# A change to a kernel

A Trainium2 kernel in raw Bass. Each change is traced through the code before it is run; then its result is given, and at the end why.

## The inputs

From the reference program:

~~~python
D_MODEL = 1024
BATCH = 1
SEQ = 512
DEPTH = 2
GRID_W = 64
CTX_LEN = 256
HEAD_DIM = 64
N_MIXERS = 4
GROUP_HEADS = D_MODEL // (N_MIXERS * HEAD_DIM)
GROUP_WIDTH = GROUP_HEADS * HEAD_DIM
KV_HEADS = GROUP_HEADS // 2
KV_WIDTH = KV_HEADS * HEAD_DIM
Q_BLOCK = 128
WINDOW = 128
ROPE_THETA = 10000.0
GLA_DK = HEAD_DIM // 2
GLA_KW = GROUP_HEADS * GLA_DK
GLA_GATE_RANK = 16
GLA_GATE_TAU = 16.0
GLA_CHUNK = 64
MLSTM_CHUNK = 64
D_FF = 4 * D_MODEL
N_MOD = 6
EPS = 1e-6
NEG = -1e30
IN_SPLITS = (GROUP_WIDTH, KV_WIDTH, KV_WIDTH,
             GROUP_WIDTH, KV_WIDTH, KV_WIDTH,
             GLA_KW, GLA_KW, GROUP_WIDTH, GROUP_WIDTH, 2 * GLA_GATE_RANK,
             GROUP_WIDTH, GROUP_WIDTH, GROUP_WIDTH, GROUP_WIDTH,
             2 * GROUP_HEADS, 2 * GROUP_HEADS)
IN_WIDTH = sum(IN_SPLITS)
kernel_name = 'hybrid_parallel_heads_dit_block'
_drawn_inputs = setup_inputs
def setup_inputs(seed: int = 0) -> dict:
    key = jax.random.key(seed)
    ks = jax.random.split(key, 24)
    f32 = jnp.float32
    nrm = lambda k, shape, s: jax.random.normal(k, shape, f32) * s
    D = D_MODEL
    return {
        'x': nrm(ks[0], (BATCH, SEQ, D), 1.0),
        'c': nrm(ks[1], (BATCH, D), 1.0),
        'ctx': nrm(ks[2], (BATCH, CTX_LEN, D), 1.0),
        'c_ctx': nrm(ks[3], (D,), 1.0),
        'w_mod': nrm(ks[4], (DEPTH, D, N_MOD * D), 0.5 * D ** -0.5),
        'b_mod': nrm(ks[5], (DEPTH, N_MOD * D), 0.02),
        'g_norm1': 1.0 + nrm(ks[6], (DEPTH, D), 0.02),
        'g_norm2': 1.0 + nrm(ks[7], (DEPTH, D), 0.02),
        'w_in': nrm(ks[8], (DEPTH, D, IN_WIDTH), D ** -0.5),
        'g_q_a': 1.0 + nrm(ks[9], (DEPTH, HEAD_DIM), 0.02),
        'g_k_a': 1.0 + nrm(ks[10], (DEPTH, HEAD_DIM), 0.02),
        'g_q_b': 1.0 + nrm(ks[11], (DEPTH, HEAD_DIM), 0.02),
        'g_k_b': 1.0 + nrm(ks[12], (DEPTH, HEAD_DIM), 0.02),
        'sink_b': nrm(ks[13], (DEPTH, GROUP_HEADS), 0.5),
        'w_gla_gate': nrm(ks[14], (DEPTH, 2, GLA_GATE_RANK, GLA_KW), GLA_GATE_RANK ** -0.5),
        'b_gla_gate': nrm(ks[15], (DEPTH, 2, GLA_KW), 0.1),
        'g_gla_out': 1.0 + nrm(ks[16], (DEPTH, HEAD_DIM), 0.02),
        'b_mlstm_i': nrm(ks[17], (DEPTH, 2, GROUP_HEADS), 0.1),
        'b_mlstm_f': 3.0 + nrm(ks[18], (DEPTH, 2, GROUP_HEADS), 0.5),
        'g_mlstm_out': 1.0 + nrm(ks[19], (DEPTH, HEAD_DIM), 0.02),
        'w_out': nrm(ks[20], (DEPTH, D, D), D ** -0.5),
        'w_mlp1': nrm(ks[21], (DEPTH, D, D_FF), D ** -0.5),
        'w_mlp2': nrm(ks[22], (DEPTH, D_FF, D), D_FF ** -0.5),
    }
def setup_inputs(seed=0):
    import zlib
    import numpy as np
    out = dict(_drawn_inputs(seed))
    spreads = {}
    factors = {'g_norm1': 6.718,
     'g_norm2': 4.381,
     'g_q_a': 8.0,
     'g_k_a': 8.0,
     'g_q_b': 8.0,
     'g_k_b': 8.0,
     'sink_b': 8.0,
     'b_gla_gate': 8.0,
     'g_gla_out': 8.0,
     'b_mlstm_i': 64.0,
     'g_mlstm_out': 64.0}
    for name, (base, spread) in spreads.items():
        noise = np.random.default_rng([zlib.crc32(name.encode()), seed]).standard_normal(out[name].shape)
        drawn = base * np.exp(spread * noise) if base else spread * noise
        out[name] = __import__('jax').numpy.asarray(drawn.astype(out[name].dtype))
    for name, factor in factors.items():
        out[name] = (out[name] * factor).astype(out[name].dtype)
    return out
~~~

## The kernel

This version passes the check below. Parts that the changes do not touch are left out, as marked.

~~~python
import numpy as np
import concourse.bass as bass
from concourse import mybir
F32 = mybir.dt.float32
F32R = mybir.dt.float32r
BF16 = mybir.dt.bfloat16
U8 = mybir.dt.uint8
ALU = mybir.AluOpType
ACT = mybir.ActivationFunctionType
AX_X = mybir.AxisListType.X
P = 128
D_MODEL = 1024
SEQ = 512
# ... lines 14 to 17 left out
HD = 64
KD = D_MODEL // P
TILES = T // P
LAT_TILES = SEQ // P
GLA_DK = 32
GATE_RANK = 16
GLA_TAU = 16.0
ROPE_THETA = 10000.0
EPS = 1e-6
BIG = 1e30
N_MOD = 6
WC = 256
MOD_SLOTS = N_MOD * D_MODEL // WC
IN_SLOTS = 12
OUT_SLOTS = D_MODEL // WC
QUARTERS = 4
BLOCKS = 4
PROJ = IN_SLOTS + OUT_SLOTS
LAYER_SLOTS = PROJ + QUARTERS * 2 * BLOCKS
PHASES = 14
FIRST_MODS = 8
FEATS = 13
G_OF = (0, 0, 1, 2, 2, 3)
MOD_AT = ((0, 0), (0, 1), (1, 0), (2, 0), (2, 1), (3, 0), (3, 1), (4, 0))
IN_MODS = len(MOD_AT)
OUT_MODS = (8, 0)
Q_MODS = 2
# ... lines 45 to 52 stand in the diff
B_TILES = ("21", "11", "12", "22")
Y_PHASES = (1, 2, 5)
FRESH = (0, 1, 2)
PAST_SUMS = (1, 4, 5)
LAST_OF_X = {8: (0, 0), 11: (1, 1), 12: (0, 1), 13: (1, 0)}
PREP_AT = 41
OUT_PARTS = ((0, 4), (4, 7), (7, 8))
LOW_PARTS = 4
KEEP_PARTS = 3
FEAT_OF = {(0, 0): 6, (0, 1): 7, (1, 0): 12, (3, 0): 10, (3, 1): 11, (4, 0): 8, (4, 1): 9,
           (6, 0): 0, (6, 1): 1, (7, 0): 2, (7, 1): 3, (8, 0): 4, (8, 1): 5}
GROUPS = [(s, m) for s in range(IN_SLOTS) for m in range(2) if (s, m) != (1, 1)]
VC_SLOT, VD_SLOT, VAB_SLOT, R_SLOT = 2, 5, 9, 10
LEVELS_AT = 22
IN_BANK = (4, 5, 6, 7, 6)
GATE_U = 4
Q_FEATS = (0, 1, 3, 4, 6, 8, 9)
ORDER = ((4, 5, 0, 1, 2, 3), (5, 4, 3, 2, 1, 0))
LEVELS = (64, 32, 16, 8, 4, 2, 1)
C_IDENT, C_BLOCK, C_SWAP = 0, P, 2 * P
C_COS = 3 * P
C_SIN = C_COS + SEQ
C_SEL = C_SIN + SEQ
C_HM = C_SEL + 8
C_KEEP = C_HM + 8
C_LEVEL = C_KEEP
C_LEFT = C_LEVEL + 8 * P
# ... lines 80 to 109 left out
def build(nc, x_in, ctx_in, w_big, w_mod, vecs, consts, gla_gate, rows, out):
    def place(name, off, shape, dt=F32):
        return nc.alloc_sbuf_tensor_at(name, [P] + list(shape), dt, offset=off)
# ... lines 113 to 121 left out
    raw = [keep(f"raw{r}", [KD, WC]) for r in range(2)]
# ... lines 123 to 166 left out
    TB = T * 4
    RH = cur[0]
    RS = RH + KD * TB
    RU = RS + KD * TB
    RV = RU + 16 * TB
    END = RV + 6 * 260 * 4 + 6 * 256 * 4 + 6 * 512 * 4
    assert END <= nc.sbuf_usable_end, (END, nc.sbuf_usable_end)
    h_hi = place("h_hi", RH, [KD, T], F32R)
    h_lo = place("h_lo", RS, [KD, T], F32R)
    yT_ab = place("yT_ab", RH, [4, T])
    y_d = place("y_d", RH + 4 * TB, [TILES, 256])
    SLOT = KD * WC * 4
    xin = [place(f"xin{j}", RU + j * D_MODEL * 4, [D_MODEL]) for j in range(TILES)]
    first_at = [RS, RS + 2 * SLOT, RU + 3 * SLOT, RU + 5 * SLOT, RS + SLOT, RH + 2 * SLOT, RU + 4 * SLOT, w_lo_at + SLOT]
    first_mod = [place(f"first_mod{j}", a, [KD, WC]) for j, a in enumerate(first_at)]
    cload = place("cload", RU, [C_ALL - C_KEEP])
    mod_b = place("mod_b", RU + SLOT, [KD, WC])
    vin = place("vin", RH, [P])
    vin1 = place("vin1", RH + P * 4, [P])
    mod_rows = place("mod_rows", RV + 6 * T * 4, [4 * WC])
    sqx = [place(f"sqx{j}", RV + j * D_MODEL * 4, [KD, P]) for j in range(2)]
    xout = place("xout", RH, [LAT_TILES, D_MODEL])
    tmp = [place(f"tmp{i}", RV + i * TB, [T]) for i in range(8)]
# ... lines 190 to 196 left out
    vd1 = place("vd1", RV, [TILES, 4, 65])
    sig_r = place("sig_r", SPARE, [3, 256])
    vc = place("vc", RV + 6 * 260 * 4, [TILES, 256])
    ro = place("ro", RV + 6 * 516 * 4, [TILES, 512])
    yT_hi = place("yT_hi", RU, [KD, T], F32R)
    yT_lo = place("yT_lo", RU + KD * TB, [KD, T], F32R)
    h_mlp = place("h_mlp", RH, [KD, T])
# ... lines 204 to 206 left out
    op_at = (RU + KD * TB, RU + KD * TB + 2 * OPB, RV + OPB)
    op_hi = [place(f"op_hi{r}", a, [4, HALF], F32R) for r, a in enumerate(op_at)]
    op_lo = [place(f"op_lo{r}", a + OPB, [4, HALF], F32R) for r, a in enumerate(op_at)]
    op_t = [place(f"op_t{r}", a + OPB, [4, HALF]) for r, a in enumerate(op_at)]
    t2b = place("t2b", RV, [4, HALF])
    row_cm = place("row_cm", RV + 3 * OPB, [D_MODEL])
    sqt = [hid[:, 2 * i:2 * i + 2, HALF:T] for i in range(2)]
    sqa = [hid[:, 2 * i:2 * i + 2, 0:HALF] for i in range(2)]
    raw_m = place("raw_m", RS, [KD, WC])
    raw21 = place("raw21", RS + SLOT, [KD, WC])
    raw22 = place("raw22", RS + 2 * SLOT, [KD, WC])
    mlp_raw = {"11": raw[0], "12": raw[1], "21": raw21, "22": raw22}
    HALF1 = SEQ // 2
    OPB1 = 4 * HALF1 * 4
    HB1 = KD * SEQ * 4
    h_mlp1 = place("h_mlp1", RH, [KD, SEQ])
    hid1 = place("hid1", RU, [KD, SEQ])
    hid_hi1 = place("hid_hi1", RU + HB1, [KD, SEQ], F32R)
    hid_lo1 = place("hid_lo1", RU + 2 * HB1, [KD, SEQ], F32R)
    op1_at = (RH + HB1, RS, RV + HB1)
    op_hi1 = [place(f"op_hi1{r}", a, [4, HALF1], F32R) for r, a in enumerate(op1_at)]
    op_lo1 = [place(f"op_lo1{r}", a + OPB1, [4, HALF1], F32R) for r, a in enumerate(op1_at)]
    op_t1 = [place(f"op_t1{r}", a + OPB1, [4, HALF1]) for r, a in enumerate(op1_at)]
    t2b1 = place("t2b1", RV, [4, HALF1])
# ... lines 231 to 237 left out
    prob = [place(f"prob{i}", RS + 6 * i * TB, [2, T]) for i in range(2)]
    probT = [place(f"probT{i}", RS + (2 + 2 * i) * TB, [12, P]) for i in range(2)]
# ... lines 240 to 244 left out
    ktc = [place(f"ktc{d}", RU + d * TB, [T]) for d in range(2)]
    r1 = place("r1", RU + 4 * TB, [T])
    r2 = place("r2", RU + 5 * TB, [T])
    lsf = place("lsf", SPARE, [T])
    bb = [place(f"bb{d}", RU + (6 + d) * TB, [T]) for d in range(2)]
    eqk = [place(f"eqk{b}", RV + 6 * 516 * 4 + b * 2 * TB, [2, T]) for b in range(2)]
    sacc = place("sacc", RX, [4, T])
    snap = place("snap", RX + 4 * TB, [2, TILES, 256])
    qe = [ft[6], ft[7]]
    qdb = place("qdb", RS, [4, T])
    ktd = place("ktd", RS + 4 * TB, [TILES, 256])
    o = RU
    wb = [place(f"wb{b}", o + b * 4096, [2, 4, P]) for b in range(2)]
    o += 8192
    vw = place("vw", o, [2, 4, 65])
    o += 2080
    t1 = place("t1", o, [2, 4, 65])
    t2 = place("t2", o + 2080, [2, 4, 65])
    hh = place("hh", o + 4160, [2, 4, 64])
    cst_d = place("cst_d", o + 6208, [2, 2, 2, 65])
    dd = place("dd", o + 8288, [2, 4])
    rd = place("rd", o + 8320, [2, 4])
    assert o + 8352 <= RU + 10 * TB
    sq_c = place("sq_c", RU + 8 * TB, [TILES, 256])
    sq_d = place("sq_d", RS, [TILES, 256])
    y_c = vc
    ps = nc.alloc_psum_tensor("ps", [P, 4096], F32)
# ... lines 272 to 279 stand in the diff
        return ps[:, b * 512 + a:b * 512 + a + n]
    def heads_of(nt):
        return ps[:, 2048:4096].rearrange("p (h c) -> p h c", h=4)[:, :, 0:nt * P]
    def pair(g, a=0, n=1024):
        return bank(2 * (g % 2), a, n)
    S = {}
    def sem(name):
        if name not in S:
            S[name] = nc.alloc_semaphore(name)
        return S[name]
    def tile_landed(name):
        return sem(f"tile_landed{('11', '12', '21', '22').index(name)}")
    def cols(j, n=1):
        return slice(j * P, (j + n) * P)
    def bc(ap, n):
        return ap.unsqueeze(2).to_broadcast([ap.shape[0], ap.shape[1], n])
    def in_mod(l, s, m):
        return FIRST_MODS + MOD_AT.index((s, m)) if l == 0 and (s, m) in MOD_AT else None
    def out_mod(l, k):
        return FIRST_MODS + IN_MODS + k
    MLP_MODS = FIRST_MODS + IN_MODS + OUT_MODS[0]
    MODS_1 = MLP_MODS + QUARTERS * Q_MODS
    assert 2 * (DEPTH * MOD_SLOTS - MODS_1) == ROWS
    MODS_L1 = MOD_SLOTS - 4
    def wide(t):
        return t[:].rearrange("p k m -> p (k m)").rearrange("p (k n) -> p k n", k=4)
    def chunk(t, c_):
# ... lines 307 to 313 left out
    def slot_landed(j):
        return sem(f"slot_landed{j}")
# ... lines 316 to 330 left out
    def key_span(m, j):
# ... lines 332 to 343 left out
        return lo, list(range(k0, k1 + 1)) + [4, 5], masks
# ... lines 345 to 383 left out
    def group_of(s, m):
        return GROUPS.index((s, m))
# ... lines 386 to 395 left out
        return tile[:, 0:n].rearrange("p (n w h) -> p n w h", w=2, h=LEVELS[li - 1])[:, :, hf, :]
    def level_ref(l, li, d):
        h = LEVELS[li - 1]
        at = level_half(bb[d], l, li, d)[:, :, h - 1 if d == 0 else 0]
        return bc(at, h)
    blk = nc.Block()
    with blk:
        @blk.sync
        def _(sp):
            sp.dma_start(vin[0:V_ALL, :], vecs[0:V_ALL, :]).then_inc(sem("c_landed"), 16)
            sp.dma_start(vin1[0:LV1, :], vecs[V_ALL:V_ALL + LV1, :]).then_inc(sem("c_landed"), 16)
            sp.dma_start(cst[:], consts[:, 0:C_KEEP]).then_inc(sem("c_landed"), 16)
            for j in range(TILES):
                src = x_in[cols(j), :] if j < LAT_TILES else ctx_in[cols(j - LAT_TILES), :]
                sp.dma_start(xin[j][:], src).then_inc(sem(f"tile_landed{j}"), 16)
            mods = Tally()
            los, sums, wts = Tally(), Tally(), Tally()
            def load_mod(idx, to=raw[1]):
                if mods.term is not None or mods.n > 0:
                    sp.wait_ge(sem("mod_summed"), mods.at(0))
                sp.dma_start(to[:], idx).then_inc(sem("mod_landed"), 16)
                mods.add()
            def load_w(idx, w):
                if w == PROJ:
                    sp.wait_ge(sem("mw_lo"), 2 * PHASES * (QUARTERS - 1) + 24)
                elif w > 0:
# ... lines 422 to 432 stand in the diff
                if isinstance(i, int):
                    src = wslot(n + 2 * BLOCKS * i)
                else:
                    src = w_big[bass.ds(i[0] * (2 * BLOCKS) + n + 2 * BLOCKS * i[1], 1)].rearrange(
                        "o p (k m) -> p (o k) m", k=KD)
                sp.dma_start(mlp_raw[name][:], src).then_inc(tile_landed(name), 16)
            def wslot(n):
                return w_big[n].rearrange("p (k m) -> p k m", k=KD)
            def mslot(n):
                return w_mod[n].rearrange("p (k m) -> p k m", k=KD)
            load_w(wslot(0), 0)
            for i in range(FIRST_MODS // 2):
                for j in (i, FIRST_MODS // 2 + i):
                    sp.dma_start(first_mod[j][:], mslot(j)).then_inc(slot_landed(j), 16)
            load_mod(mslot(FIRST_MODS))
            load_w(wslot(1), 1)
            sp.wait_ge(sem("x_trans"), TILES)
            sp.dma_start(mod_b[:], mslot(FIRST_MODS + 1)).then_inc(sem(f"tile_landed{TILES - 1}"), 16)
            mods.add()
            sp.dma_start(cload[:], consts[:, C_KEEP:C_ALL]).then_inc(sem("masks_landed"), 16)
            sp.wait_ge(sem("cs_ready"), 1)
            sp.dma_start(cs_row.rearrange("o (k p) -> p (o k)", p=P), cs[:, :, 0],
                         allow_slow_non_contiguous=True).then_inc(sem("row_landed"), 16)
            for l in range(DEPTH):
                sp.dma_start(rowc[:], rows[l:l + 1, :].to_broadcast([P, rows.shape[1]])).then_inc(sem("lay_landed"), 16)
                sp.dma_start(wg[:], gla_gate[l]).then_inc(sem("lay_landed"), 16)
                w0, d0 = l * PROJ, l * LAYER_SLOTS
                for s in range(IN_SLOTS):
                    for m in range(2):
# ... lines 462 to 470 stand in the diff
                        ks = slice(s * KD // KEEP_PARTS, (s + 1) * KD // KEEP_PARTS)
                        sp.dma_start(x_keep.rearrange("p (k t) -> p k t", k=KD)[:, ks, :],
                                     xT[:, ks, :]).then_inc(sem("x_kept"), 16)
                if l == 0:
                    load_mod(mslot(out_mod(l, 0)))
                sp.wait_ge(sem("qk_ready"), 6 * (l + 1))
                sp.wait_ge(sem("x_kept"), 16 * KEEP_PARTS * (l + 1))
                sp.dma_start(xT[:], x_keep.rearrange("p (k t) -> p k t", k=KD)).then_inc(sem("x_back"), 16)
                load_w(wslot(d0 + IN_SLOTS + 2), w0 + IN_SLOTS + 2)
                if l == 0:
                    load_mod(mslot(out_mod(l, 1)))
                load_w(wslot(d0 + IN_SLOTS + 3), w0 + IN_SLOTS + 3)
                if l == DEPTH - 1:
                    def load1(name, n, q):
                        sp.dma_start(mlp_raw[name][:], wslot(d0 + PROJ + 2 * BLOCKS * q + n)).then_inc(tile_landed(name), 16)
                    def block1(name, q):
                        load1(name, ("11", "12", "21", "22").index(name), q)
                    def op_store1(P_):
                        sp.wait_ge(sem("op_lo"), OP1 + 4 + P_)
                        for x, t in enumerate((op_hi1, op_lo1)):
                            sp.dma_start(op_cache1[P_, x].rearrange("p (k t) -> p k t", k=4),
                                         t[P_ % 3][:].bitcast(F32)).then_inc(slot_landed(P_ % 3), 16)
                    def op_load1(P_, q, q_before, P_before):
                        sp.wait_ge(sem("big_done"), big1(q_before, P_before, 1))
                        for x, t in enumerate((op_hi1, op_lo1)):
# ... lines 496 to 506 stand in the diff
                            if q == 0:
                                op_store1(P_)
                            elif P_ >= 3:
                                op_load1(P_, q, q, P_ - 3)
                        more = q + 1 < QUARTERS
                        for P_ in range(4):
                            operand1(P_)
                        sp.wait_ge(sem("mw_sum"), SUM1 + 8 * q + 4)
                        load1("21", BLOCKS, q)
                        operand1(4)
                        operand1(5)
                        if q > 0:
                            operand1(6)
                        sp.wait_ge(sem("mw_lo"), lo1(q, 4, 1))
                        load1("11", BLOCKS + 1, q)
                        if q == 0:
                            operand1(6)
                        sp.wait_ge(sem("mw_lo"), lo1(q, 5, 1))
                        load1("12", BLOCKS + 2, q)
                        if more:
                            op_load1(1, q + 1, q, 4)
                        sp.wait_ge(sem("mw_lo"), lo1(q, 6, 1))
                        load1("22", BLOCKS + 3, q)
                        if more:
                            op_load1(2, q + 1, q, 5)
                            op_load1(0, q + 1, q, 6)
                            for s, name in enumerate(B_TILES):
# ... lines 534 to 549 left out
                sp.wait_ge(sem("row_landed"), 16)
                sp.dma_start(row_cm[:], cs_row.to_broadcast([P, D_MODEL])).then_inc(sem("row_landed"), 16)
                bigs = Tally()
                bigs.n = slot_done(PROJ - 1)
                def mlp_loads(i, off, first, last):
                    def mod(j):
                        if i is None:
                            load_mod(mslot(MLP_MODS + Q_MODS * off + j), raw_m)
                        else:
                            load_mod(w_mod[bass.ds(i * Q_MODS + (MLP_MODS + Q_MODS * off + j), 1)]
# ... lines 560 to 562 left out
                    def op_store(P_):
                        sp.wait_ge(sem("op_lo"), 4 + P_)
                        for x, t in enumerate((op_hi, op_lo)):
                            sp.dma_start(op_cache[P_, x].rearrange("p (k t) -> p k t", k=4),
                                         t[buf(P_)][:].bitcast(F32)).then_inc(slot_landed(buf(P_)), 16)
                    def op_load(P_, ahead=0):
                        sp.wait_ge(sem("big_done"), bigs.at(2 * op_user_before(P_) + 2 + 2 * PHASES * ahead))
                        for x, t in enumerate((op_hi, op_lo)):
                            sp.dma_start(t[buf(P_)][:].bitcast(F32),
                                         op_cache[P_, x].rearrange("p (k t) -> p k t", k=4)).then_inc(slot_landed(buf(P_)), 16)
                    def row_pair(r, ahead=0):
                        n = MODS_1 + Q_ROWS // 2 * (off + ahead - 1) + r
                        if r > 0:
                            sp.wait_ge(sem("row_done"), rows_n.at(2 * r))
                        if i is None:
                            src = mslot(n)
                        else:
                            src = w_mod[bass.ds(i * (Q_ROWS // 2) + n, 1)].rearrange("o p (k m) -> p (o k) m", k=KD)
                        sp.dma_start(raw_m[:], src).then_inc(sem("row_landed"), 16)
# ... lines 582 to 607 left out
                    if not first:
                        sp.wait_ge(sem("row_done"), rows_n.at(Q_ROWS))
# ... lines 610 to 612 left out
                        sp.wait_ge(sem("mw_sum"), sums.at(8 + 4))
                        block("21", 1, 0)
                        sp.wait_ge(sem("mw_lo"), los.at(PHASES + 10))
                        block("11", 1, 0)
                        sp.wait_ge(sem("mw_lo"), los.at(PHASES + 12))
                        block("12", 1, 0)
                        op_load(0, 1)
                        sp.wait_ge(sem("mw_lo"), los.at(PHASES + 14))
                        block("22", 1, 0)
                        op_load(1, 1)
                        sp.wait_ge(sem("mod_summed"), mods.at(0))
                        row_pair(0, 1)
                        op_load(2, 1)
                    sums.add(16)
                    los.add(2 * PHASES)
                    bigs.add(2 * PHASES)
                    if not first:
                        rows_n.add(Q_ROWS)
                rows_n = Tally()
                looped = [(sums, 16), (los, 2 * PHASES), (mods, Q_MODS), (bigs, 2 * PHASES), (rows_n, Q_ROWS)]
                mlp_loads(None, 0, True, False)
                with sp.Fori(0, QUARTERS - 2) as i:
                    for t, per in looped:
                        t.enter(i, per)
                    mlp_loads(i, 1, False, False)
                for t, per in looped:
                    t.leave(QUARTERS - 2)
# ... lines 640 to 647 stand in the diff
                sp.wait_ge(sem(done), n)
                sp.dma_start(out.rearrange("(j p) c -> p j c", p=P)[:, :, k0 * P:k1 * P],
                             xout[:, :, k0 * P:k1 * P]).then_inc(sem("out_stored"), 16)
            sp.wait_ge(sem("out_stored"), 16 * len(OUT_PARTS))
        @blk.gpsimd
        def _(gp):
            def low(n, r):
                gp.wait_ge(sem("hi_ready"), n)
                for x in range(LOW_PARTS):
                    ks = slice(x * KD // LOW_PARTS, (x + 1) * KD // LOW_PARTS)
                    ins = nc.gpsimd.tensor_tensor(w_lo[r][:, ks, :], raw[0][:, ks, :],
                                                  w_hi[r][:, ks, :].bitcast(F32), ALU.subtract)
                ins.then_inc(sem("lo_ready"), 1)
            def lows(a, b):
                with gp.Fori(0, (b - a) // 2) as i:
                    low(i * 2 + (a + 1), 0)
                    low(i * 2 + (a + 2), 1)
            c = {}
            def T_(name):
                return c.setdefault(name, Tally())
            def gla_step(l, q):
                n = n_q(l)
                def exponents(li):
                    ek = eqk[li % 2][:, 1, :]
                    tt = nc.gpsimd.tensor_tensor
                    tt(level_half(ek, l, li, 0), level_ref(l, li, 0), level_half(bb[0], l, li, 0), ALU.subtract)
# ... lines 674 to 726 left out
        def _(act):
# ... lines 728 to 732 left out
            def split_hi(w, i=None):
# ... lines 734 to 745 left out
                nc.scalar.activation(w_hi[w % 2][:], raw[0][:], ACT.Copy).then_inc(sem("hi_ready"), 1)
# ... lines 747 to 775 left out
            def rstd(at, src):
                act.wait_ge(sem("ms_ready"), T_("ms").add())
                step(nc.scalar.activation(tmp[3][:, at], src, ACT.Ln, bias=eps[:, 0:1], scale=1.0 / D_MODEL))
                nc.scalar.activation(tmp[3][:, at], tmp[3][:, at], ACT.Exp, scale=-0.5).then_inc(sem("rstd_ready"), 1)
            def norm_mlp(l, n_t, high_w):
# ... lines 781 to 784 left out
                for th in range(2):
                    at = slice(th * h, (th + 1) * h)
                    step(nc.scalar.activation(tmp[3][:, at], bank(4, th * h, h), ACT.Ln, bias=eps[:, 0:1],
                                              scale=1.0 / D_MODEL))
# ... lines 789 to 967 left out
            def in_proj(l):
                scale = {6: GLA_DK ** -0.5, 10: HD ** -0.5, 11: HD ** -0.5}
                pending = None
                for s in range(IN_SLOTS):
                    for m in range(2):
# ... lines 973 to 976 left out
                        if s > 0 and in_mod(l, s, m) is not None:
                            pending = MOD_AT.index((s, m))
# ... lines 979 to 996 left out
            def attention(l):
# ... lines 998 to 1025 left out
                for u, (m, j, p) in enumerate(pairs):
# ... lines 1027 to 1103 left out
            def mlp_quarter1(q):
                def high_a1(P_):
                    if P_ >= 3:
                        act.wait_ge(sem("big_done"), big1(0, P_ - 3, 1))
                        act.wait_ge(slot_landed(P_ % 3), op_landed1(0, P_ - 3))
# ... lines 1109 to 1115 left out
                def past_sums1(P_, c_):
# ... lines 1117 to 1125 left out
                    else:
                        act.wait_ge(sem("hid_ev"), EV1 + 6 * q + 2 * PAST_SUMS.index(P_) + c_ + 1)
# ... lines 1128 to 1158 left out
            def mlp_quarter(l, n_t, first, last, norm_next=False):
                h = n_t // 2
                def high_a(P_):
# ... lines 1162 to 1164 left out
                    if first and 0 <= u < 7:
                        act.wait_ge(slot_landed(buf(u)), 16 + 32 * (u // 3 + 1))
# ... lines 1167 to 1181 left out
                def past_sums(P_, c_):
# ... lines 1183 to 1187 left out
                    elif P_ in (1, 4, 5, 6):
                        if P_ == 6:
                            act.wait_ge(sem("big_done"), big.at(2 * P_ + c_ + 1))
                        else:
                            act.wait_ge(sem("hid_ev"), hev.at(2 * PAST_SUMS.index(P_) + c_ + 1))
# ... lines 1193 to 1230 left out
            for l in range(DEPTH):
# ... lines 1232 to 1258 left out
                if l == DEPTH - 1:
# ... lines 1260 to 1262 left out
                    for i, (k0, k1) in enumerate(OUT_PARTS[:2]):
# ... lines 1264 to 1293 left out
        def _(dve):
# ... lines 1295 to 1332 left out
            sum_n = Tally()
            def mod_out(s, i=None, src=bank(6, 0, 4)):
                dve.wait_ge(sem("mod_used"), mod_n.at(FIRST_MODS + 1))
                mod_n.add()
                if i is None and s < MODS_L1:
                    a, b = modall[:, 4 * s:4 * s + 4], lvec(0, LV_BMOD + 2 * s, 2)
                elif i is None:
                    a, b = modall[:, 4 * s:4 * s + 4], vcol[1][:, 2 * (s - MODS_L1):2 * (s - MODS_L1) + 2]
                else:
                    a = modall[:, bass.ds(i * (4 * Q_MODS) + 4 * s, 4)]
                    b = vcol[1][:, bass.ds(i * (2 * Q_MODS) + 2 * (s - MODS_L1), 2)]
                v.tensor_tensor(a.rearrange("p (m c) -> p m c", c=2), src.rearrange("p (m c) -> p m c", c=2),
                                bc(b, 2), ALU.add).then_inc(sem("mod_out"), 1)
            def mod_copy(src=bank(7, 256, WC), ahead=1):
                dve.wait_ge(sem("mod_summed"), sum_n.at(ahead))
                dve.wait_ge(sem("mod_used"), sum_n.at(FIRST_MODS))
                v.tensor_copy(mod_part[:], src).then_inc(sem("mod_copied"), 1)
                sum_n.add()
            m_first = 2 * (MODS_1 - MOD_SLOTS)
            def row_sum(w, c_, m, i=None):
                at = 2 * (MOD_SLOTS * 2 + m)
                to = modall[:, at:at + 1] if i is None else modall[:, bass.ds(i * (2 * Q_ROWS) + at, 1)]
                v.scalar_tensor_tensor(w, w, 1.0, c_, ALU.mult, ALU.mult, accum_out=to).then_inc(sem("row_done"), 1)
            def row_bias(a, b):
                dve.wait_ge(sem("row_done"), b)
                at = modt[1][:].rearrange("p (m c) -> p m c", c=2)[:, m_first + a:m_first + b, 0]
                step(v.tensor_tensor(at, at, lvec(1, LV_BMOD + m_first + a, b - a), ALU.add))
# ... lines 1360 to 1371 stand in the diff
                                ALU.add).then_inc(sem("acc_added"), 1)
            def low_w0():
                dve.wait_ge(sem("hi_ready"), 1)
                v.tensor_tensor(w_lo[0][:], raw[0][:], w_hi[0][:].bitcast(F32), ALU.subtract).then_inc(sem("lo_ready"), 1)
            def add_square(k, n_t):
                if k > 0:
                    dve.wait_ge(sem("sq_ready"), T_("sq").n + k + 1)
                    if k >= 2:
                        dve.wait_ge(sem("acc_added"), T_("acc").n + k - 1)
                    v.tensor_tensor(tmp[2][:, 0:n_t], tmp[0][:, 0:n_t] if k == 1 else tmp[2][:, 0:n_t],
                                    tmp[k % 2][:, 0:n_t], ALU.add).then_inc(sem("acc_added"), 1)
                if k == KD - 1:
                    T_("sq").add(KD)
                    T_("acc").add(KD - 1)
            def norm(l, which, n_t):
                mt = modt[l][:].rearrange("p (m c) -> p m c", c=2)
                m0 = 8 if which == 1 else 32
                first = l == 0 and which == 1
                def first_rows(j):
                    dve.wait_ge(sem("mod_used"), 2 * j + 2)
                    v.tensor_copy(mod_rows[:, j % 2 * 512:j % 2 * 512 + 512], bank(7)).then_inc(sem("mod_rows_ready"), 1)
                def first_gain(j):
                    dve.wait_ge(sem("mod_cols"), j + 1)
                    for m in (2 * j, FIRST_MODS + 2 * j):
                        ins = v.tensor_tensor(mt[:, m:m + 2, :], bank(6, 2 * m, 4).rearrange("p (m c) -> p m c", c=2),
                                              bc(lvec(0, LV_BMOD + m, 2), 2), ALU.add)
                    step(ins)
# ... lines 1399 to 1477 left out
            def gla_step(l, q):
# ... lines 1479 to 1523 left out
                elif 0 <= x < 16:
# ... lines 1525 to 1531 left out
                    if x == 3:
                        dve.wait_ge(sem("snap_ready"), 5 * (l + 1))
                        st = snap[:].rearrange("p d j (h c) -> p (d j) h c", c=64)
                        mask = hm8[:, 0:4].unsqueeze(1).unsqueeze(3).to_broadcast([P, 2 * TILES, 4, 64])
# ... lines 1536 to 1559 left out
            def gate_gain(l, which):
                nj = n_q(l) // P
                half = ro[:, 0:nj, which * 256:(which + 1) * 256]
                gain = rowc[:, 4 + 256 * which:260 + 256 * which].unsqueeze(1).to_broadcast([P, nj, 256])
# ... lines 1564 to 1587 left out
            def merge(l, li, hf):
# ... lines 1589 to 1594 left out
                v.copy_predicated(
                    sacc[:, :, j0 * P:(j0 + nt) * P].rearrange("p h (t c) -> p h t c", c=P),
                    lmask[:, li, :].unsqueeze(1).unsqueeze(1).to_broadcast([P, 4, nt, P]),
                    heads_of(nt).rearrange("p h (t c) -> p h t c", c=P)).then_inc(sem("lev_merged"), 1)
            def scans(d):
                one = ones[:, 0:1].to_broadcast([P, P])
# ... lines 1601 to 1612 left out
            def mlstm_gates(l, part):
# ... lines 1614 to 1626 left out
                elif part == 1:
# ... lines 1628 to 1630 left out
                    one = ones[64:68, 0:1].to_broadcast([4, P])
                    one1 = ones[96:100, 0:1].to_broadcast([4, P])
# ... lines 1633 to 1885 left out
            def t_sum1(n):
                if n != 2:
                    P_ = {1: 2, 3: 4, 4: 6}[n]
                    to = op_t1[P_ % 3][:]
                    if P_ >= 3:
                        dve.wait_ge(sem("big_done"), big1(0, P_ - 3, 1))
                        dve.wait_ge(slot_landed(P_ % 3), op_landed1(0, P_ - 3))
# ... lines 1893 to 1909 left out
            def s2_s4_1(q, c_):
# ... lines 1911 to 1913 left out
                v.tensor_tensor(s2, chunk(raw22, c_), chunk(raw[0], c_), ALU.subtract).then_inc(sem("mw_sum"), 1)
                dve.wait_ge(sem("mw_sum"), SUM1 + 8 * q + (5, 7)[c_])
                dve.wait_ge(sem("mw_lo"), lo1(q, 1, c_))
                at = chunk(raw[1], c_)
                v.tensor_tensor(at, at, s2, ALU.subtract).then_inc(sem("mw_sum"), 1)
            def s3_1(q, c_):
# ... lines 1920 to 1923 left out
                at = chunk(raw[0], c_)
# ... lines 1925 to 1983 left out
            def s3(n, c_):
                dve.wait_ge(tile_landed("21"), land.at(16 * (n + 1)))
                dve.wait_ge(sem("mw_lo"), los.at(PHASES * n + c_ + 1))
                at = chunk(raw[0], c_)
                v.tensor_tensor(at, at, chunk(raw21, c_), ALU.subtract).then_inc(sem("mw_sum"), 1)
            def t_sum(l, n_t, part, n, first):
# ... lines 1990 to 1992 left out
                if n != 2:
# ... lines 1994 to 1997 left out
                    if first and 0 <= u < 7:
                        dve.wait_ge(slot_landed(buf(u)), 16 + 32 * (u // 3 + 1))
# ... lines 2000 to 2041 left out
            def mlp_quarter(l, n_t, i, first, last, norm_next=False):
# ... lines 2043 to 2064 left out
                def s2_s4(part, c_):
# ... lines 2066 to 2068 left out
                    v.tensor_tensor(s2, chunk(raw22, c_), chunk(raw[0], c_), ALU.subtract).then_inc(sem("mw_sum"), 1)
                    dve.wait_ge(sem("mw_sum"), sums.at(8 * part + (5, 7)[c_]))
                    dve.wait_ge(sem("mw_lo"), los.at(PHASES * part + 2 + c_ + 1))
                    at = chunk(raw[1], c_)
# ... lines 2073 to 2085 left out
                def row_pair(r):
                    dve.wait_ge(sem("row_landed"), rowl.at(16 * (r + 1)))
                    for x in range(2):
                        m = m_first + 2 * r + x
                        if last:
                            row_sum(row_m[:, x, :], row_cm[:], m + Q_ROWS * (QUARTERS - 2))
                        else:
                            row_sum(row_m[:, x, :], row_cm[:], m, i)
                rows = bank(7, 0, WC)
                for P_ in range(PHASES):
# ... lines 2096 to 2135 left out
                    if not first and P_ in ROW_SLOTS:
                        row_pair(ROW_SLOTS.index(P_))
# ... lines 2138 to 2142 left out
                        s2_s4(part, 0)
                evict(13, 1)
                mod_result(1)
                if norm_next:
                    add_sq(7, 0, 0)
                    add_sq(8, 0, 1)
                    T_("sq").add(8)
                    T_("acc").add(6)
            for l in range(DEPTH):
                n_t = T if l == 0 else SEQ
                if l == 0:
                    for j in range(TILES):
                        tile_sum(j)
                    T_("sq").add(TILES)
                    T_("acc").add(TILES)
                norm(l, 1, T)
                in_proj(l)
                attention(l)
                stage_end()
                mlstm(l)
                stage_end()
                finish(l)
                dve.wait_ge(sem("x_back"), 16 * (l + 1))
                for k in range(2 * OUT_SLOTS):
                    if 2 <= k < OUT_MODS[l] + 2:
                        mod_copy()
                    if k == 0:
# ... lines 2170 to 2175 stand in the diff
                        for c_ in range(2):
                            if l == 0:
                                low_w(0, c_)
                                s3(0, c_)
                            else:
                                low_w1(0, 0, c_)
                                s3_1(0, c_)
                if l == 0:
                    mod_copy()
                if l == DEPTH - 1:
                    def low_second1():
                        low_a1(1)
                        low_w1(0, 1, 0)
                        low_w1(0, 1, 1)
                    ophi.n = OP1
                    norm_mlp(l, n_t, low_second1)
                    s1_1(0, 0)
                    s1_1(0, 1)
                    t_sum1(1)
                    low_w1(0, 2, 0)
                    low_w1(0, 2, 1)
                    t_sum1(2)
                    low_a1(2)
                    for q in range(QUARTERS):
                        mlp_quarter1(q)
                    continue
                def low_second():
# ... lines 2203 to 2241 left out
        def _(pe):
# ... lines 2243 to 2268 left out
            def first_rows(j):
                for x in range(2):
                    at = j + x * FIRST_MODS // 2
                    pe.wait_ge(slot_landed(at), 16)
# ... lines 2273 to 2281 left out
            def mod_rows_sum(at=7 * 512 + 256, src=raw[1]):
# ... lines 2283 to 2295 left out
            def feature_pair(g, r, mov, n_ts, ready, with_mods=False):
                for k in range(KD):
# ... lines 2298 to 2309 left out
                    for m in range(2):
                        spans = [(0, SEQ)] + ([(SEQ, T)] if n_ts[m] == T else [])
                        for q, (w, hl) in enumerate(passes(r)):
# ... lines 2313 to 2317 left out
            def feature_group(g, r, m, mov, n_t, ready=None, step=None):
                spans = [(0, SEQ)] + ([(SEQ, T)] if n_t == T else [])
                for k in range(KD):
                    if ready is not None:
                        pe.wait_ge(ready[0], ready[1] + k + 1)
                    for q, (w, hl) in enumerate(passes(r)):
# ... lines 2324 to 2332 left out
            def norm_sum(n_t, acc=tmp[2], n=KD - 1):
                pe.wait_ge(sem("acc_added"), T_("acc").add(n))
                all_ones = ones[:, 0:1].to_broadcast([P, P])
# ... lines 2336 to 2339 left out
            def gate_columns(l, q):
# ... lines 2341 to 2347 left out
                if q == 1:
                    for d in range(2):
                        for p_ in range(2):
                            for hf in range(2):
                                h = 4 * d + 2 * p_ + hf
                                a = 5 * 512 + 256 + (2 * d + p_) * TILES
                                ins = mm(ps[64 * hf:64 * hf + 64, a:a + TILES], sel[:, h:h + 1].to_broadcast([P, 64]),
# ... lines 2355 to 2454 left out
            def in_proj(l):
                h0 = T_("h").n
                pending = False
                for s in range(IN_SLOTS):
                    r = wts.n % 2
                    for m in range(2):
# ... lines 2461 to 2481 left out
                        else:
                            j0, n = token_tiles(l, s, m)
                            for j in range(j0, j0 + n):
                                for k in range(KD):
                                    for q, (w, hl) in enumerate(passes(r)):
# ... lines 2487 to 2494 left out
            def attention(l):
# ... lines 2496 to 2501 left out
                def scores(u):
# ... lines 2503 to 2506 left out
                    if masks:
                        for hb in range(2):
                            if u >= 1:
                                pe.wait_ge(sem("exp_done"), e0 + 2 * u - 1 + hb)
                            for x_, (mk, at) in enumerate(masks):
# ... lines 2512 to 2546 left out
                def values(u):
                    m, j, p = pairs[u]
                    _, keys, _ = key_span(m, j)
                    n_lat = len(keys) - 2
                    if n_lat:
                        pe.wait_ge(sem("ea_ready"), T_("ea").add())
                        pe.wait_ge(sem("eb_ready"), T_("eb").add())
                    pe.wait_ge(sem("ec_ready"), ec0 + u + 1)
                    if p == 0 and u >= 2:
                        pe.wait_ge(sem("yab_ready"), y0 + u // 2)
                    for t, kt in enumerate(keys):
                        at = (t, 8 + t) if t < n_lat else (4 + t - n_lat, 6 + t - n_lat)
                        for hb in range(2):
                            ins = mm(ps[64 * hb:64 * hb + 64, 7 * 512 + p * P:7 * 512 + p * P + P],
                                     v_ab[:, kt, m * P + 64 * hb:m * P + 64 * hb + 64], probT[u % 2][:, at[hb], :],
                                     start=(t == 0), stop=(t == len(keys) - 1))
                    ins.then_inc(sem("pv_done"), 1)
                    if p == 1:
                        jp = u // 2 % 2
                        pe.wait_ge(sem("rs_ready"), T_("rs").add())
                        for p_ in range(2):
                            for hb in range(2):
                                at = 7 * 512 + 256 + p_ * P
                                ins = mm(ps[64 * hb:64 * hb + 64, at:at + P],
                                         rs[:, jp, 2 * p_ + hb:2 * p_ + hb + 1].to_broadcast([P, 64]), ident,
                                         start=True, stop=True)
                        ins.then_inc(sem("bc_done"), 1)
                scores(0)
                for u in range(n):
                    if u + 1 < n:
                        scores(u + 1)
                    if u >= 1:
                        values(u - 1)
                    transposes(u)
                values(n - 1)
                T_("exp").add(2 * n), T_("yab").add(n // 2), T_("ec").add(n)
            def mlstm(l):
# ... lines 2584 to 2593 left out
                for s in range(TILES):
# ... lines 2595 to 2598 left out
                    for d in outs:
                        j = ORDER[d][s]
                        mk = (p_after, p_before)[d]
                        mm(bank(d), ident_b[:], mk[:].unsqueeze(1).to_broadcast([P, 4, P]), start=True, stop=False)
                        for h in range(4):
                            ins = mm(bank(d, h * P, P), sel[:, 4 * d + h:4 * d + h + 1].to_broadcast([P, P]),
# ... lines 2605 to 2649 left out
            def out_proj(l, n_t):
# ... lines 2651 to 2653 left out
                for s in range(OUT_SLOTS):
                    r = wts.n % 2
                    pe.wait_ge(sem("lo_ready"), wts.add())
                    if s == 0:
                        for k in range(KD):
# ... lines 2659 to 2665 left out
                            for m in range(2):
                                for q, (w, hl) in enumerate(passes(r)):
# ... lines 2668 to 2695 left out
            def mlp_quarter1(q):
                def product1(P_):
# ... lines 2698 to 2701 left out
                    def term(g, k):
                        for x, (w, hl) in enumerate(w3):
# ... lines 2704 to 2707 left out
                    for c_ in range(2):
# ... lines 2709 to 2722 left out
                        else:
                            if q == 0:
                                pe.wait_ge(sem("op_lo"), OP1 + 4 + P_)
                            else:
                                pe.wait_ge(slot_landed(ra), op_landed1(q, P_))
# ... lines 2728 to 2731 left out
                def part_group(s, m, kh):
# ... lines 2733 to 2735 left out
                    for k in range(4 * kh, 4 * kh + 4):
# ... lines 2737 to 2740 left out
                        for x, (w, hl) in enumerate(passes(r)):
# ... lines 2742 to 2765 left out
            def product(P_, n_t, first):
# ... lines 2767 to 2771 left out
                def term(g, k):
                    for q, (w, hl) in enumerate(w3):
# ... lines 2774 to 2777 left out
                for c_ in range(2):
# ... lines 2779 to 2796 left out
                    else:
                        if first or P_ >= 7:
                            pe.wait_ge(sem("op_lo"), oplo.at(4 + P_ if first else P_ - 6))
                        else:
                            pe.wait_ge(slot_landed(ra), opl[ra].at(32 * (P_ // 3 + 1)))
# ... lines 2802 to 2819 left out
            def half_sum(th):
                pe.wait_ge(sem("acc_added"), T_("acc").add(4 if th == 1 else 2))
                all_ones = ones[:, 0:1].to_broadcast([P, P])
# ... lines 2823 to 2875 left out
def _mod_slots(w):
    n = 2 * D_MODEL
    rows = w[:, n:].T.reshape(-1, 2, P, D_MODEL).transpose(0, 2, 1, 3)
    return np.concatenate([_slots(w[:, :n]), rows.reshape(-1, P, 2 * D_MODEL)])
def _blocks(w):
    h = D_MODEL // 2
# ... lines 2882 to 2887 left out
    at, c = {}, 0
    for n, w in names:
        at[n] = np.arange(c, c + w)
# ... lines 2891 to 2903 left out
def _out_rows():
    pairs = [np.arange(256 * m + 64 * h, 256 * m + 64 * h + 64) for m in range(2) for h in (0, 2, 1, 3)]
    return np.concatenate(pairs + [np.arange(512, D_MODEL)])
def _constants():
# ... lines 2908 to 2933 left out
    for i, h in enumerate(LEVELS):
# ... lines 2935 to 2939 left out
def kernel(**inputs):
# ... lines 2941 to 2945 left out
    for l in range(DEPTH):
        mods.append(_slots(a["w_mod"][l]) if l == 0 else _mod_slots(a["w_mod"][l]))
        w_in = np.zeros((D_MODEL, len(cols_)), a["w_in"].dtype)
# ... lines 2949 to 2951 left out
        for q in range(QUARTERS):
            w = D_MODEL
# ... lines 2954 to 2974 left out
    out = nc.dram_tensor("out", (SEQ, D_MODEL), F32, kind="ExternalOutput").ap()
# ... lines 2976 to 2978 left out
~~~

## The check

Each version is built for the chip and then run in the instruction-level simulator with its race detector on. The run must end, and the outputs must be finite and agree with the reference within bounds. A version can fail by a data race, a semaphore race, a deadlock, NaN or inf, wrong values, a read of memory that it has not written, or a refusal by the build. The simulator fills memory that was never written with NaN and refuses most reads of bytes that still belong to an earlier tile. The race detector takes semaphore waits and drains, with what follows from them, as order. Queue order serves between TensorE's matmuls and transposes, except in the row-tile case below; on another engine it does not order a compute instruction's write after an earlier compute instruction's read, whatever the distance. It also counts as data races, when nothing orders them, two engines on one PSUM bank and 32-partition quadrant, reads included; two matmuls from different row tiles of one tiling mode into one bank and quadrant; and two Pool instructions in which different Q7 cores both read or both write the same 16 partitions, the cores being counted from each operand's start partition. A wait on an engine's compute instruction covers its earlier compute instructions. Most reads of SBUF or PSUM bytes last written under another tensor's name are refused, padding included.

## Change 1, to the kernel above

~~~diff
--- before.py
+++ after.py
@@ -45,8 +45,9 @@
 Q_ROWS = 8
 M_ROWS = Q_ROWS * (QUARTERS - 1)
 ROW_SLOTS = (0, 2, 4, 5)
-ROW_AT = (4, 8, 17, 21, 25, 29, 33, 37)
-ROWS = M_ROWS + len(ROW_AT)
+LAST_ROWS = 8
+ROWS_BEHIND = {3: (0, 1), 4: (2, 3, 4), 6: (5, 6, 7)}
+ROWS = M_ROWS + LAST_ROWS
 A_PHASES = 7
 B_SLOTS = 4
 Q1_STEPS = 2 * A_PHASES + 2 * B_SLOTS
@@ -272,8 +273,9 @@
     x_keep = nc.dram_tensor("x_keep", (P, KD * T), F32).ap()
     row_m = raw_m[:].rearrange("p k m -> p (k m)").rearrange("p (x k) -> p x k", x=2)
     cs_row = nc.dram_tensor("cs_row", (1, D_MODEL), F32).ap()
-    row_w = raw[1][:].rearrange("p k m -> p (k m)")[:, 0:D_MODEL]
-    row_c = raw[1][:].rearrange("p k m -> p (k m)")[:, D_MODEL:2 * D_MODEL]
+    rows_at = [RH + i * D_MODEL * 4 for i in range(6)] + [RS + i * D_MODEL * 4 for i in range(2)]
+    last_row = [place(f"last_row{i}", a, [D_MODEL]) for i, a in enumerate(rows_at)]
+    row_c = place("row_c", RV + HB1, [D_MODEL])
     op_cache = nc.dram_tensor("op_cache", (7, 2, P, 4 * HALF), F32).ap()
     op_cache1 = nc.dram_tensor("op_cache1", (7, 2, P, 4 * HALF1), F32).ap()
     def bank(b, a=0, n=512):
@@ -422,11 +424,6 @@
                     sp.wait_ge(sem("lo_ready"), w)
                 sp.dma_start(raw[0][:], idx).then_inc(landed(w)[0], 16)
                 wts.add()
-            def load_row(i):
-                if i > M_ROWS:
-                    sp.wait_ge(sem("row_done"), i)
-                at = i % 2 * D_MODEL
-                sp.dma_start(row_w, w_mod[MODS_1 + i // 2][:, at:at + D_MODEL]).then_inc(sem("row_landed"), 16)
             def load_block(name, i, part):
                 b = ("11", "12", "21", "22").index(name)
                 n = PROJ + part * BLOCKS + b
@@ -462,9 +459,6 @@
                         if in_mod(l, s + 1, m) is not None:
                             load_mod(mslot(in_mod(l, s + 1, m)))
                     load_w(wslot(d0 + s + 2), w0 + s + 2)
-                    for i, q in enumerate(ROW_AT):
-                        if l == 1 and i > 0 and (q - 1) // 4 == s:
-                            load_row(M_ROWS + i)
                     if s == 0:
                         sp.wait_ge(sem("t_ready"), KD + 3 * KD * l)
                     if s < KEEP_PARTS:
@@ -496,11 +490,16 @@
                             sp.dma_start(t[P_ % 3][:].bitcast(F32),
                                          op_cache1[P_, x].rearrange("p (k t) -> p k t", k=4)).then_inc(slot_landed(P_ % 3), 16)
                     sp.wait_ge(sem("big_done"), slot_done(w0 + IN_SLOTS))
+                    sp.dma_start(row_c[:], cs_row.to_broadcast([P, D_MODEL])).then_inc(slot_landed(3), 16)
+                    for x, group in enumerate(ROWS_BEHIND.values()):
+                        for i in group:
+                            at = i % 2 * D_MODEL
+                            sp.dma_start(last_row[i][:], w_mod[MODS_1 + (M_ROWS + i) // 2][:, at:at + D_MODEL]).then_inc(
+                                slot_landed(3 + x), 16)
                     block1("21", 0)
                     block1("22", 0)
                     sp.wait_ge(sem("lo_ready"), 2 * PROJ)
                     block1("11", 0)
-                    sp.wait_ge(sem("row_done"), ROWS)
                     block1("12", 0)
                     for q in range(QUARTERS):
                         def operand1(P_):
@@ -640,8 +639,6 @@
                 mlp_loads(None, QUARTERS - 1, False, True)
                 load_w(wslot(LAYER_SLOTS), PROJ)
                 sp.wait_ge(sem("mw_lo"), 2 * PHASES * (QUARTERS - 1) + 26)
-                sp.dma_start(row_c, cs_row.to_broadcast([P, D_MODEL])).then_inc(sem("row_landed"), 16)
-                load_row(M_ROWS)
                 load_w(wslot(LAYER_SLOTS + 1), PROJ + 1)
                 sp.wait_ge(sem("x_done"), 8 + 14 * QUARTERS)
             for (done, n), (k0, k1) in zip((("out_ready", 4), ("out_ready", 8), ("out_last", 2)), OUT_PARTS):
@@ -1360,12 +1357,14 @@
             def row_at(l, q):
                 if l == 1 and q == 1:
                     row_bias(0, M_ROWS)
-                if l == 1 and q in ROW_AT:
-                    i = ROW_AT.index(q)
-                    dve.wait_ge(sem("row_landed"), 16 * (2 + M_ROWS // 2 + 1 + i + 1))
-                    row_sum(row_w, row_c, m_first + M_ROWS + i)
-                    if i == len(ROW_AT) - 1:
-                        row_bias(M_ROWS, ROWS)
+            def rows_behind(l, k):
+                if l == 0 or k not in ROWS_BEHIND:
+                    return
+                dve.wait_ge(slot_landed(3 + list(ROWS_BEHIND).index(k)), 16 + 48)
+                for i in ROWS_BEHIND[k]:
+                    row_sum(last_row[i][:], row_c[:], m_first + M_ROWS + i)
+                if k == 6:
+                    row_bias(M_ROWS, ROWS)
             def tile_sum(j):
                 dve.wait_ge(sem("sq_ready"), j + 1)
                 v.tensor_reduce(tmp[4][:, cols(j)], sqx[j % 2][:].rearrange("p k t -> p t k"), AX_X,
@@ -2170,6 +2169,7 @@
                         dve.wait_ge(sem("mod_out"), mod_n.at(1))
                     residual(l, n_t, k, 16)
                     add_square(k, n_t)
+                    rows_behind(l, k)
                     if 2 <= k < OUT_MODS[l] + 2:
                         mod_out(out_mod(l, k - 2))
                     if k == 6:
~~~

### Trace

1. The diff, hunk by hunk.
 - Constants: `ROW_AT` goes. `LAST_ROWS = 8` and `ROWS_BEHIND = {3: (0, 1), 4: (2, 3, 4), 6: (5, 6, 7)}` come in.
 - Buffers: the `row_w`/`row_c` views of `raw[1]` go. `last_row[0..7]` are placed in RH and RS, and `row_c` at `RV + HB1`.
 - SP: `load_row` goes.
 - SP in_proj: the calls of `load_row` go.
 - SP, last layer: after the `big_done` wait come one `row_c` load and eight row loads on `slot_landed(3..5)`. The `row_done` wait before `block1("12", 0)` goes.
 - SP, end of layer 0: the `row_c` load and row 24's load go.
 - DVE: the `row_at` branch becomes `rows_behind(l, k)`.
 - DVE out projection: `rows_behind(l, k)` is called after `add_square(k, n_t)`.

2. Constants. `M_ROWS` = 8·3 = 24, so `ROWS` = 32 as before. `MODS_1` = 8 + 8 + 8 + 8 = 32, and the assert wants 2·(48 − 32) = 32: equal. `ROWS_BEHIND` covers 0..7 once each.

3. Which row does each load fetch? The old source was `w_mod[MODS_1 + i // 2]` with absolute i. The new one is `w_mod[MODS_1 + (M_ROWS + i) // 2][:, at:at + D_MODEL]` with `at = i % 2 * D_MODEL`. For i = 0 that is slot 44, half 0; for i = 3, slot 45, half 1; for i = 7, slot 47, half 1. As 24 is even, the parity is unchanged. Each is [128, 1024] into [128, 1024]. The sum goes to `m_first + M_ROWS + i` = 40..47, as before.

4. Addresses. TB = 3072, KD·TB = 24576, SLOT = 8192, HB1 = 16384, OPB1 = 4096.
 - `last_row[0..5]` fill RH to RH + 24576, exactly up to RS.
 - `last_row[6..7]` fill RS to RS + 8192. `raw21` begins at RS + 8192 and `raw22` at RS + 16384, so the neighbouring `block1` loads are disjoint.
 - `row_c` is RV + 16384 to RV + 20480. The asserted RV span is 6240 + 6144 + 12288 = 24672, so it stays inside.
 No space is added. The operands of `row_sum` are fp32 SBUF tensors starting at partition 0, legal for VectorE.

5. Who held RH before the loads? `yT_ab` is RH to RH + 12288, and `y_d` reaches RH + 18432. Could a row overwrite them while they are still being read? SP first waits `big_done` at `slot_done(w0 + IN_SLOTS)`, the completion of the first out slot. That slot contracts over all eight k of the split y operand in RU, so the splits and the transposes feeding them must have finished. The lines of `finish` are left out. The printed dependency, every k consumed by slot 0, closes the data side.

6. RS: `sq_d` is RS to RS + 6144 and feeds the normalisation of y_d, also upstream of slot 0. `raw_m` there served layer 0's MLP. In layer 1, `qdb`, `ktd` and `prob` have consumers that precede y. The same wait covers them.

7. RV: `row_c` lies on `ro` (RV + 12384 to RV + 24672), whose gains are applied before y is complete. Does the out projection itself use those bytes? `add_square` uses `tmp[0]`, `tmp[1]` and `tmp[2]`, ending at RV + 9216. `tmp[3]` ends at 12288 and `tmp[4]` at 15360. Only `tmp[5]` (15360..18432) and `tmp[6]` (18432..21504) would overlap. The body of `residual` is left out, and nothing printed in this loop touches them.

8. `cs_row` in DRAM was written early, and SP itself has `sp.wait_ge(sem("row_landed"), 16)` before its first reuse. The new read follows in SP's program after that completion wait.

9. Landing counts. `slot_landed(3)`, `(4)` and `(5)` each get 16 from the `first_mod` loads. Then:
 - `(3)`: `row_c` 16, rows 0 and 1 32, total 64.
 - `(4)`: rows 2, 3, 4, 48, total 64.
 - `(5)`: rows 5, 6, 7, 48, total 64.
 The DVE waits for `16 + 48` = 64 on all three. Can a partial mixture satisfy this? The Trainium skill's DMA page warns that two DMAs in flight on one semaphore can fill each other's counts. Here the threshold is the grand total, reachable only when all have landed. The MLP operand traffic uses `P_ % 3`, and `op_hi` has three buffers, so it stays on 0..2. `row_c` is covered at k = 4 and 6 by the earlier wait at k = 3 on the same engine.

10. Can those increments race with PE's old `pe.wait_ge(slot_landed(at), 16)`? Those waits belong to layer 0's first norm. The new DMAs follow a layer-1 PE completion through `big_done`, hence come after them.

11. Deadlock at k = 3? The DVE waits for row DMAs. SP issues them after `load_w(..., w0 + IN_SLOTS + 3)`, with w = 31, which waits `lo_ready` ≥ 31. That is the low part of weight 30, out slot 2. Weight 30 needs its high part from ScalarE, and its buffer back from slot 0's matmuls. Could ScalarE be stuck behind the DVE? By then `add_square(3)` has required `sq_ready` + 4, so ScalarE has squared k = 3. Square 4 needs product k = 4, which needs weight 30 split. The split must therefore come before square 4 in ScalarE's order, whatever the exact line. PE groups 2 and 3 have been consumed too. SP reaches the loads, and no wait stands between them. At k = 4 and k = 6 all DMAs are already issued. No cycle.

12. Removed wait `row_done` ≥ `ROWS` before `block1("12", 0)`. It guarded `raw[1]`, then holding `row_w`/`row_c`. Nothing uses `raw[1]` for rows now. Its last users are layer 0's block "12" passes, and SP still waits `mw_lo` ≥ 2·14·3 + 26 = 110 at the point where it once loaded `row_c` there. Layer 1 has no modulation load, as `in_mod` returns None for l = 1 and `load_mod` of `out_mod` is under `l == 0`. Closed.

13. `row_landed`: the removed loads were its last ones, and the removed DVE wait was the only printed one counting them. The quarter waits use `rowl` on the earlier pairs. `row_done`: 24 from the quarters, then 2, 3 and 3, giving 32. `row_bias(0, M_ROWS)` waits 24 at q = 1, and `row_bias(M_ROWS, ROWS)` waits 32 at k = 6. Both are met by earlier DVE instructions.

14. Are m = 40..47 needed earlier? `norm` for the second norm has m0 = 32, and the out residual takes 16. Columns 40..47 are the sixth modulation part, the MLP gate, used after k = 6. The bias add goes through `step`, as before.

15. Who overwrites the row buffers afterwards? `h_mlp1` is RH to RH + 16384 (rows 0..3). `op_hi1[0]`/`op_lo1[0]` are rows 4 and 5, `op_hi1[1]`/`op_lo1[1]` rows 6 and 7, and `op_hi1[2]` is `row_c`. VectorE queue order would not suffice here for the detector. But `row_bias(M_ROWS, ROWS)` waits for `row_done` 32, so all eight `row_sum` reads and in-place writes are complete before `norm_mlp`. The ScalarE operand parts derive from the normalised data, which comes later. The work printed at the end of the loop, `low_w1` and `s3_1`, touches weight buffers and `raw[0]`, `raw21`, none of which is a row buffer.

16. Names. `last_row{i}` and `row_c` are written by DMA and read under the same name. Later tensors on those bytes are written before being read. `ROW_AT` has no remaining printed use.

17. Weighing. No fault is found. The riskiest new access is the load of `row_c` and `last_row` over `ro`, `yT_ab` and `y_d`. It is closed by `sp.wait_ge(sem("big_done"), slot_done(w0 + IN_SLOTS))` in front and by the `row_done` 32 wait behind. What stays unseen is whether `residual` or the `finish` lines touch RV + 16384. The forecast is a pass.

Verdict before the run: it passes the check (chance of passing: 83 in 100).

### Result

The version passed the check.

## Why change 1 passed

A near version failed with a semaphore race:

~~~text
SemaphoreRace: DVE (I-6650) waits for semaphore $121 row_landed >= 256, which can be met by SP (I-653) (incremented it to 240), SP (I-654) (incremented it to 256) and also by SP (I-660) (incremented it to 352), SP (I-661) (incremented it to 368): on hardware the wait may pass after either.
~~~

From that version to this one:

~~~diff
--- before.py
+++ after.py
@@ -491,9 +491,10 @@
                                          op_cache1[P_, x].rearrange("p (k t) -> p k t", k=4)).then_inc(slot_landed(P_ % 3), 16)
                     sp.wait_ge(sem("big_done"), slot_done(w0 + IN_SLOTS))
-                    sp.dma_start(row_c[:], cs_row.to_broadcast([P, D_MODEL])).then_inc(sem("row_landed"), 16)
-                    for i in range(LAST_ROWS):
-                        at = i % 2 * D_MODEL
-                        sp.dma_start(last_row[i][:], w_mod[MODS_1 + (M_ROWS + i) // 2][:, at:at + D_MODEL]).then_inc(
-                            sem("row_landed"), 16)
+                    sp.dma_start(row_c[:], cs_row.to_broadcast([P, D_MODEL])).then_inc(slot_landed(3), 16)
+                    for x, group in enumerate(ROWS_BEHIND.values()):
+                        for i in group:
+                            at = i % 2 * D_MODEL
+                            sp.dma_start(last_row[i][:], w_mod[MODS_1 + (M_ROWS + i) // 2][:, at:at + D_MODEL]).then_inc(
+                                slot_landed(3 + x), 16)
                     block1("21", 0)
                     block1("22", 0)
@@ -1360,6 +1361,6 @@
                 if l == 0 or k not in ROWS_BEHIND:
                     return
+                dve.wait_ge(slot_landed(3 + list(ROWS_BEHIND).index(k)), 16 + 48)
                 for i in ROWS_BEHIND[k]:
-                    dve.wait_ge(sem("row_landed"), 16 * (2 + M_ROWS // 2 + 1 + i + 1))
                     row_sum(last_row[i][:], row_c[:], m_first + M_ROWS + i)
                 if k == 6:
~~~

The easiest place to break is the landing count. Nine DMAs (`row_c` and eight rows) are issued with no wait between them.

In the near version all nine incremented `row_landed`, from 224 up to 368. The DVE waited for `16 * (2 + M_ROWS // 2 + 1 + i + 1)`, which is 256 at i = 0. The message says this wait can be met by the increments to 240 and 256, and also by those to 352 and 368. Reaching 256 therefore does not show that `row_c` and row 0 have landed. The rule comes from the message. The Trainium skill's DMA page agrees: DMAs do not complete in issue order, and two in flight on one semaphore can fill each other's counts.

The passing version splits the nine over `slot_landed(3 + x)`. Each semaphore already holds 16 from `first_mod` and gains exactly 48: `row_c` with rows 0 and 1, then rows 2 to 4, then rows 5 to 7. The one wait per group, `16 + 48`, is the full total, so no later increment can stand in for a missing one. `row_c` is covered for the later groups by the DVE's wait at k = 3.

Reuse of the row buffers is closed by `row_bias(M_ROWS, ROWS)`, which waits for `row_done` 32 before `norm_mlp`.

On a chip. No chip run of this version is shown, and a pass in the simulator leaves that open.

The trace in hindsight. The forecast was right. Step 9 decided it: 16 + 16 + 32, 16 + 48 and 16 + 48 all make 64, the grand total, and it named the shared-semaphore hazard that felled the near version.

One wording in step 9 goes further than the printed code: "The MLP operand traffic uses `P_ % 3`". Layer 0 is printed with `slot_landed(buf(P_))`; only layer 1 is printed with `P_ % 3`. The range 0 to 2 rests there on the three entries of `op_at`, as `buf` is left out.

Steps 5, 6 and 7 rested on left-out lines: `finish`, `slot_done` and `residual`. The pass settles, for the simulator, the doubt over `RV + 16384` and the old contents of RH and RS, and that no cycle arises at k = 3.

To carry over. When a change issues several DMAs without waits between them, check that each wait on a semaphore they share counts every increment on it that is ordered neither after the wait nor after the increments the wait counts; where a consumer is to wait for only some of them, see that those have a semaphore of their own or that the rest are so ordered.
